# A change to a kernel

A Trainium2 kernel in raw Bass. Each change is traced through the code before it is run; then its result is given, and at the end why.

## The inputs

From the reference program:

~~~python
D_MODEL = 2048
BATCH = 1
SEQ = 512
DEPTH = 1
DEC_BATCH = 8
DEC_SEQ = 4
PAST_LEN = 4096
PAGE_SIZE = 128
N_META = 16
NORM_EPS = 1e-6
A_WIDTH = D_MODEL
A_HEAD = 64
A_HEADS = A_WIDTH // A_HEAD
DECAY_LORA = max(32, int(round(1.8 * D_MODEL ** 0.5 / 32)) * 32)
AAA_LORA = max(32, int(round(1.8 * D_MODEL ** 0.5 / 32)) * 32)
LNX_EPS = 64e-5
B_HEADS = 4
B_KDIM = D_MODEL // 2
B_VDIM = D_MODEL
B_HK = B_KDIM // B_HEADS
B_HV = B_VDIM // B_HEADS
GATE_LORA = 16
GATE_TAU = 16.0
CHUNK = 64
SHIFT_COLS = 3 * A_WIDTH + DECAY_LORA + AAA_LORA
SHIFT_SPLITS = (A_WIDTH, 2 * A_WIDTH, 3 * A_WIDTH, 3 * A_WIDTH + DECAY_LORA)
REST_SIZES = (A_WIDTH, B_KDIM, B_KDIM, B_VDIM, GATE_LORA, B_VDIM, D_MODEL, D_MODEL)
REST_SPLITS = tuple(int(i) for i in np.cumsum(REST_SIZES)[:-1])
N_COLS = SHIFT_COLS + sum(REST_SIZES)
kernel_name = "hybrid_rwkv7_gla_gated_decoder_step"
_drawn_inputs = setup_inputs
def setup_inputs(seed: int = 0) -> dict:
    key = jax.random.key(seed)
    ks = jax.random.split(key, 24)
    nrm = lambda k, s, sc: jax.random.normal(k, s, jnp.float32) * sc
    D = D_MODEL
    return {
        "x_prompt": nrm(ks[0], (BATCH, SEQ, D), 1.0),
        "x_sample": nrm(ks[1], (DEC_BATCH, DEC_SEQ, D), 1.0),
        "state_rwkv": nrm(ks[2], (DEPTH, DEC_BATCH, A_HEADS, A_HEAD, A_HEAD), 0.5),
        "state_shift": nrm(ks[3], (DEPTH, DEC_BATCH, SHIFT_COLS), 1.0),
        "state_gla": nrm(ks[4], (DEPTH, DEC_BATCH, B_HEADS, B_HK, B_HV), 1.0),
        "meta_tokens": nrm(ks[5], (N_META, D), 1.0),
        "norm_pre": 1.0 + nrm(ks[6], (DEPTH, D), 0.05),
        "w_in": nrm(ks[7], (DEPTH, D, N_COLS), D ** -0.5),
        "rwkv_mu": jax.random.uniform(ks[8], (DEPTH, SHIFT_COLS), jnp.float32, 0.0, 1.0),
        "rwkv_w0": jax.random.uniform(ks[9], (DEPTH, A_WIDTH), jnp.float32, -6.0, 0.0),
        "rwkv_w2": nrm(ks[10], (DEPTH, DECAY_LORA, A_WIDTH), DECAY_LORA ** -0.5),
        "rwkv_a0": nrm(ks[11], (DEPTH, A_WIDTH), 0.1),
        "rwkv_a2": nrm(ks[12], (DEPTH, AAA_LORA, A_WIDTH), AAA_LORA ** -0.5),
        "rwkv_k_k": 0.85 + nrm(ks[13], (DEPTH, A_WIDTH), 0.05),
        "rwkv_k_a": 1.0 + nrm(ks[14], (DEPTH, A_WIDTH), 0.05),
        "rwkv_r_k": nrm(ks[15], (DEPTH, A_HEADS, A_HEAD), 0.1),
        "rwkv_lnx_w": 1.0 + nrm(ks[16], (DEPTH, A_WIDTH), 0.05),
        "rwkv_lnx_b": nrm(ks[17], (DEPTH, A_WIDTH), 0.01),
        "gla_gk_w2": nrm(ks[18], (DEPTH, GATE_LORA, B_KDIM), GATE_LORA ** -0.5),
        "gla_gk_b": nrm(ks[19], (DEPTH, B_KDIM), 0.1),
        "gla_norm_w": 1.0 + nrm(ks[20], (DEPTH, B_HV), 0.05),
        "w_out": nrm(ks[21], (DEPTH, D, D), D ** -0.5),
        "norm_post": 1.0 + nrm(ks[22], (DEPTH, D), 0.05),
    }
def setup_inputs(seed=0):
    import zlib
    import numpy as np
    out = dict(_drawn_inputs(seed))
    spreads = {}
    factors = {'rwkv_lnx_b': 8.0}
    for name, (base, spread) in spreads.items():
        noise = np.random.default_rng([zlib.crc32(name.encode()), seed]).standard_normal(out[name].shape)
        drawn = base * np.exp(spread * noise) if base else spread * noise
        out[name] = __import__('jax').numpy.asarray(drawn.astype(out[name].dtype))
    for name, factor in factors.items():
        out[name] = (out[name] * factor).astype(out[name].dtype)
    return out
~~~

## The kernel

This version passes the check below. Parts that the changes do not touch are left out, as marked.

~~~python
from contextlib import ExitStack
from itertools import chain
import numpy as np
import concourse.bass as bass
from concourse import mybir
F32 = mybir.dt.float32
F32R = mybir.dt.float32r
I32 = mybir.dt.int32
ACT = mybir.ActivationFunctionType
ALU = mybir.AluOpType
MUL, ADD, SUB, MIN, MAX = ALU.mult, ALU.add, ALU.subtract, ALU.min, ALU.max
ds = bass.ds
P = 128
D = 2048
KT = D // P
META, SEQ, NSEQ, TS = 16, 512, 8, 4
TP = META + SEQ
T = TP + NSEQ * TS
TOK = T - META
HALF = T // 2
C = 64
# ... lines 22 to 27 stand in the diff
GN = GF + 1
HEAD, LORA, GLORA = 64, 96, 16
SHIFT = 3 * D + 2 * LORA
NPAIR = D // P
BH, BK_, BV = 4, 256, 512
# ... lines 33 to 40 left out
ZW = 1 + TP + NSEQ * (TS + 1)
DV, DS, DG = 55, 11, 5
DED = 2
DCV, DCS, DCG = 66, 24, 3
# ... lines 45 to 47 left out
        self.sem, self.name, self.per = ctx.enter_context(nc.semaphore(name)), name, per
        self.count = self.bias = 0
    def next(self, i):
        self.count += 1
        return self.at(i, self.count)
    def at(self, i, k):
        assert k + self.bias > 0, self.name
        return i * self.per + (k + self.bias)
# ... lines 56 to 59 left out
def build(nc, x_prompt, x_sample, state_rwkv, state_shift, state_gla, meta_tokens, norm_pre, w_in, rwkv_mu, rwkv_w0,
# ... lines 61 to 63 left out
    with ctx:
        def sb(name, shape, dt=F32):
            return ctx.enter_context(nc.sbuf_tensor(name, shape, dt))
        def sig(name, per=0):
            return Signal(ctx, nc, name, per)
        psum = ctx.enter_context(nc.psum_tensor("psum", [P, 8, 512], F32))
        bank = [psum[:, n, :] for n in range(8)]
# ... lines 71 to 75 left out
        ident = sb("ident", [P, P])
# ... lines 77 to 110 left out
        class Projection:
# ... lines 112 to 138 left out
            def steps(self, pe, i, t, width=P, first=0, tokens=HALF):
                for half in range(2):
                    cols = slice(first + half * tokens, first + (half + 1) * tokens)
                    for k in range(KT):
# ... lines 143 to 149 left out
                        mm = pe.matmul(out, lo, act_hi[:, k, cols], start=False, stop=(k == KT - 1))
# ... lines 151 to 158 left out
        ar = Arena()
# ... lines 160 to 166 left out
        a_pool, a_ones, a_eps = sig("a_pool"), sig("a_ident"), sig("a_eps")
        v_order, s_order = sig("a_vector"), sig("a_scalar")
        waited = sig("waited")
        rows_of = [P, P, P, P, LAST]
        with nc.Block() as block:
            @block.sync
            def _(sp):
# ... lines 174 to 185 left out
                for t, cols in enumerate(((3 * D, COL_GLO), (3 * D + LORA,))):
                    for half in range(2):
                        sp.wait_ge(pb.lo.sem, pb.lo.at(0, 2 * t - 1 + half))
                        for n, col in enumerate(cols):
                            width, rows = (GLORA if n else LORA), slice(half * D // 2, (half + 1) * D // 2)
# ... lines 191 to 193 left out
            def _(pool):
# ... lines 195 to 197 left out
                pool.affine_select(out=ident[:, :], in_=ident[:, :], compare_op=ALU.not_equal, fill=1.0, base=0,
                                   pattern=[[-1, P]], channel_multiplier=1).then_inc(a_ones.sem, 1)
# ... lines 200 to 311 left out
            def _(pe):
                pe.wait_ge(a_ones.sem, 1)
                for t in range(5):
                    n = rows_of[t]
                    pe.wait_ge(a_xs.sem, t + 1)
                    for g in range(4):
                        if t:
                            pe.wait_ge(a_lo.sem, 4 * (t - 1) + g + 1)
                        for k in range(4):
                            mm = pe.transpose(bank[g][:, k * P:k * P + n], x_in[t][0:n, (4 * g + k) * P:(4 * g + k + 1) * P],
# ... lines 322 to 332 left out
        def to_shift_buffer(eng, i, mine, proj, t, z, n=P, halves=(0, 1)):
# ... lines 334 to 341 left out
            nc.scalar.copy(z[0:n, 1 + HALF:1 + TP], bank[1][0:n, 0:TP - HALF]).then_inc(mine.sem, 1)
            eng.wait_ge(mine.sem, mine.next(i))
            nc.scalar.copy(shift_buffers(z)[0:n, :, 1:], bank[1][0:n, TP - HALF:HALF].rearrange("p (s t) -> p s t", s=NSEQ)).then_inc(proj.evacuated.sem, 1)
            eng.wait_ge(proj.evacuated.sem, proj.evacuated.next(i))
        def token_shift(eng, i, mine, z, out, mu, n=P, done=None, scratch=None):
# ... lines 347 to 349 left out
            eng.tensor_tensor(seqs(scratch)[0:n], z5[0:n, :, 0:TS], z5[0:n, :, 1:], SUB).then_inc(mine.sem, 1)
            eng.wait_ge(mine.sem, mine.next(i))
            eng.scalar_tensor_tensor(out=out[0:n, 0:TP], in0=scratch[0:n, 0:TP], scalar=mu, in1=z[0:n, 1:1 + TP],
                                          op0=MUL, op1=ADD).then_inc(mine.sem, 1)
            eng.wait_ge(mine.sem, mine.next(i))
            signal = done or mine
            eng.scalar_tensor_tensor(out=seqs(out)[0:n], in0=seqs(scratch)[0:n], scalar=mu, in1=z5[0:n, :, 1:],
                                          op0=MUL, op1=ADD).then_inc(signal.sem, 1)
            eng.wait_ge(signal.sem, signal.next(i))
        ar = Arena()
        zb_ = [ar(ZW) for _ in range(2)]
        scratch = ar(T)
        v_order, s_order, g_order = sig("b_vector"), sig("b_scalar"), sig("b_pool")
        seeded, shifted, saved = sig("b_seeded"), sig("b_shifted"), sig("b_saved")
        with nc.Block() as block:
            @block.gpsimd
            def _(pool):
                mine, i = g_order, 0
# ... lines 368 to 373 left out
                for t in range(2):
# ... lines 375 to 377 left out
                    pool.tensor_copy(shift_out[0:LORA, 48 + t, 1:9], shift_buffers(zb_[t])[0:LORA, :, TS]).then_inc(saved.sem, 1)
                    pool.wait_ge(saved.sem, saved.next(i))
            @block.scalar
            def _(act):
                mine, i = s_order, 0
                pb.split_hi(act, 0, mine, 1, widths[1], landed=48)
                for half in range(2):
                    act.wait_ge(pb.half.sem, pb.half.at(i, half + 1))
                    nc.scalar.copy(gate_low[:, half * HALF:(half + 1) * HALF], bank[half][LORA:LORA + GLORA, 0:HALF]).then_inc(mine.sem, 1)
# ... lines 387 to 405 left out
        ar = Arena()
# ... lines 407 to 411 left out
        v_rows = ar(GN, BV)
        qk = [ar(T) for _ in range(2)]
        exp_ = [ar(T) for _ in range(2)]
        q_s = exp_
        att = ar(GN, GC)
# ... lines 417 to 438 stand in the diff
        lora_first = ar.at - BK_
# ... lines 440 to 445 stand in the diff
            return own_signals[-1]
        scope = ctx.enter_context(ExitStack())
# ... lines 448 to 452 left out
        def load_rwkv(sp, i, t):
            col = TILES[t % 6] + t // 6 * P
            pd.load(sp, i, t, lambda h: w_in[0, h * D // 2:(h + 1) * D // 2, ds(i * P + col, P)])
        v_order, s_order, g_order = own("c_vector", DCV), own("c_scalar", DCS), own("c_pool", DCG)
        v_first, s_first = own("c_vector_first"), own("c_scalar_first")
        o_all = arena[:, o_first:o_first + 4 * T].rearrange("p (n t) -> p n t", n=4)
        gk_done, gk_x, gk_abs, gk_ln = own("c_gk_done", 2), own("c_gk_x", 2), own("c_gk_abs", 2), own("c_gk_ln", 2)
        level_diff, level_exp, level_ready = own("c_level_diff", 14), own("c_level_exp", 14), own("c_level_ready", 7)
        level_done, level_taken = own("c_level_done", 8), own("c_level_taken", 8)
        b_exp, kd_diff, kd_exp, kd_ready, kd_turned, kd_rows_ready = (own("c_" + n, 2) for n in (
            "b_exp", "kd_diff", "kd_exp", "kd_ready", "kd_turned", "kd_rows"))
# ... lines 464 to 470 stand in the diff
        rows8_done, v_8_ready, kd_8_ready, o_rows_done, o_rows_ready = (own("c_" + n, 1) for n in (
            "rows8_done", "v_8", "kd_8", "o_rows_done", "o_rows"))
# ... lines 473 to 480 stand in the diff
            n = T if level <= TS else TP if level <= TAIL else NF * C
            return x[:, 0:n].rearrange("p (n h u) -> p n h u", h=2, u=level // 2)
        def span_ends(x):
            return ((x[:, 0:GF * GC].rearrange("p (c t) -> p c t", c=GF), slice(0, GF)),
                    (x[:, GF * GC:TP].unsqueeze(1), slice(GF, GN)), (seqs(x), slice(GN, GN + NSEQ)))
# ... lines 486 to 489 left out
        with nc.Block() as block:
            @block.sync
            def _(sp):
                sp.sem_inc(pc.lo.sem, 2)
                def load(i, t):
                    n = t % 12
                    first, step, n = ((COL_K, BK_, n), (COL_Q, BK_, n - 2), (COL_V, BV, n - 4), (COL_ZB, BV, n - 8))[
# ... lines 497 to 510 left out
            def _(pool):
                def load_gate(at):
                    pool.dma_start(gk_w[LORA:LORA + GLORA, :], gla_gk_w2[0, :, at]).then_inc(load_gk.sem, 16)
                load_gate(slice(0, BK_))
                def load_lora(at):
                    for n, w in enumerate((rwkv_w2, rwkv_a2)):
                        pool.dma_start(lora_w[n][0:LORA, :], w[0, :, at]).then_inc(load_low.sem, 16)
                load_lora(slice(0, P))
# ... lines 519 to 530 stand in the diff
                            pool.affine_select(out=m, in_=m, compare_op=ALU.is_ge, fill=0.0, base=base,
                                               pattern=[[-sign * level, GC // level], [0, level // 2]], channel_multiplier=sign).then_inc(mine.sem, 1)
                            pool.wait_ge(mine.sem, mine.next(i))
                pool.memset(member_c, 1.0).then_inc(mine.sem, 1)
                pool.wait_ge(mine.sem, mine.next(i))
                pool.memset(pick, 0.0).then_inc(mine.sem, 1)
                pool.wait_ge(mine.sem, mine.next(i))
                pool.memset(place, 0.0).then_inc(mine.sem, 1)
# ... lines 539 to 549 stand in the diff
                    pool.wait_ge(mine.sem, mine.next(i))
                    pool.affine_select(out=place[rows], in_=place[rows], compare_op=ALU.not_equal, fill=1.0, base=0,
                                       pattern=[[-1, NSEQ * TS]], channel_multiplier=1).then_inc(mine.sem, 1)
# ... lines 553 to 555 left out
                pool.memset(v_rows[:, GF, :], 0.0).then_inc(mine.sem, 1)
# ... lines 557 to 559 left out
                pool.memset(span_start[:, 0:GF * GC].rearrange("p (c t) -> p c t", c=GF)[:, :, C:C + 1], 1.0).then_inc(mine.sem, 1)
# ... lines 561 to 565 left out
                for n in range(2):
                    pool.memset(q_tail[n], 0.0).then_inc(mine.sem, 1)
                    pool.wait_ge(mine.sem, mine.next(i))
                pool.sem_inc(stored.sem, 1)
                def head_of(i, last=False):
# ... lines 571 to 578 stand in the diff
                        pool.wait_ge(gk_done.sem, gk_done.at(i, 2))
                        pool.sem_inc(waited.sem, 1)
                        load_gate(ds(i * BK_ + BK_, BK_))
                    for n in range(2):
                        pool.wait_ge(q_s_ready.sem, q_s_ready.at(i, n + 1))
                        pool.sem_inc(waited.sem, 1)
                        pool.tensor_copy(q_tail[n][:, 0:TAIL], q_s[n][:, MAIN:TP]).then_inc(mine.sem, 1)
                        pool.wait_ge(mine.sem, mine.next(i))
                        pool.sem_inc(waited.sem, 1)
                        signal = tails_ready if n else mine
# ... lines 589 to 614 stand in the diff
                    pool.sem_inc(stored.sem, 1)
                    mine.close()
# ... lines 617 to 620 left out
            def _(act):
                act.sem_inc(pc.half.sem, 3)
                act.sem_inc(tail_root.sem, 1)
                activation, copy = nc.scalar.activation, nc.scalar.copy
# ... lines 625 to 667 left out
                def head_of(i, last=False):
# ... lines 669 to 759 left out
                    gate_of(3, 1)
                    if last:
# ... lines 762 to 768 stand in the diff
                            act.wait_ge(sq_added.sem, sq_added.at(i, n - 1))
                        activation(qk[min(n, 1)][:, 0:MAIN], o_g[n][:, 0:MAIN], ACT.Square).then_inc(squared.sem, 1)
# ... lines 771 to 773 left out
                    activation(exp_[0][:, 0:MAIN], bank[3], ACT.Sqrt, scale=16.0 / BV, bias=tiny[:, 3:4]).then_inc(root.sem, 1)
                    act.wait_ge(root.sem, root.next(i))
# ... lines 776 to 787 stand in the diff
                    activation(sq_tail[:, 0:4 * LAST].rearrange("p (n t) -> p n t", n=4), o_all[:, :, MAIN:T], ACT.Square).then_inc(tail_squared.sem, 1)
                    act.wait_ge(tail_squared.sem, tail_squared.next(i))
# ... lines 790 to 799 left out
                    activation(rs_tail, bank[3][:, 0:LAST], ACT.Sqrt, scale=16.0 / BV, bias=tiny[:, 3:4]).then_inc(tail_root.sem, 1)
# ... lines 801 to 808 left out
            def _(dve):
                tt, stt = dve.tensor_tensor, dve.scalar_tensor_tensor
# ... lines 811 to 815 left out
                def gate_scan(i, mine, head, n):
                    dve.wait_ge(gk_ln.sem, gk_ln.at(i, 2 * head + n + 1))
                    stt(out=exp_[n], in0=b_g[n], scalar=0.0, in1=qk[n], op0=MIN, op1=SUB).then_inc(mine.sem, 1)
                    dve.wait_ge(mine.sem, mine.next(i))
                    dve.tensor_tensor_scan(b_g[n], span_start, exp_[n], 0.0, MUL, ADD).then_inc(mine.sem, 1)
# ... lines 821 to 832 left out
                def head_of(i, last=False):
                    restart()
# ... lines 835 to 841 stand in the diff
                        dve.copy_predicated(att[:, 0:GF, :], bc(m, GF).bitcast(I32), bank[2].rearrange("p (c t) -> p c t", c=GF)).then_inc(signal.sem, 1)
                        dve.wait_ge(signal.sem, signal.next(i))
                        if w:
                            dve.sem_inc(waited.sem, 1)
                            dve.copy_predicated(att[0:w, GF, 0:w], m[0:w, 0:w].bitcast(I32), bank[3][0:w, 0:w]).then_inc(level_taken.sem, 1)
                            dve.wait_ge(level_taken.sem, level_taken.next(i))
                    def diff(level):
                        L = LEVELS[level]
                        for n in range(2):
                            b = blocks(b_g[n], L).rearrange("p n h u -> p n (h u)")
                            mid = b[:, :, L // 2 - 1:L // 2]
                            tt(blocks(exp_[n], L).rearrange("p n h u -> p n (h u)"), b, mid.to_broadcast(list(b.shape)), SUB).then_inc(level_diff.sem, 1)
                            dve.wait_ge(level_diff.sem, level_diff.next(i))
                    def factors(level):
                        L = LEVELS[level]
                        for n in range(2):
                            dve.wait_ge(level_exp.sem, level_exp.at(i, 2 * level + n - 1))
                            for h, x in enumerate((k_g[n], q_g[n])):
                                signal = level_ready if n and h else mine
                                tt(blocks(qk[n], L)[:, :, h, :], blocks(exp_[n], L)[:, :, h, :], blocks(x, L)[:, :, h, :], MUL).then_inc(signal.sem, 1)
                                dve.wait_ge(signal.sem, signal.next(i))
                    def rows(n):
# ... lines 864 to 870 left out
                    def gate(n, half):
                        dve.wait_ge(gate_tanh.sem, gate_tanh.at(i, 2 * n + half + 1))
                        pc.evacuated.count = 2 * (8 + n) + half
                        if half:
                            stt(out=gz_tail[:, n, :], in0=gz[n][:, MAIN:T], scalar=1.0, in1=bank[1][:, MAIN - HALF:HALF], op0=ADD, op1=MUL).then_inc(mine.sem, 1)
                            dve.wait_ge(mine.sem, mine.next(i))
                        cols = slice(HALF, MAIN) if half else slice(0, HALF)
                        stt(out=gz[n][:, cols], in0=gz[n][:, cols], scalar=1.0, in1=bank[half][:, 0:cols.stop - cols.start], op0=ADD, op1=MUL).then_inc(pc.evacuated.sem, 1)
                        dve.wait_ge(pc.evacuated.sem, pc.evacuated.next(i))
                    def state(c):
# ... lines 881 to 884 left out
                        for n in range(2):
                            signal = s_ready if n else mine
                            if c:
                                stt(out=gstate[c % 2][:, n, :], in0=gstate[(c - 1) % 2][:, n, :], scalar=ends[:, n, c:c + 1],
                                    in1=bank[b + n], op0=MUL, op1=ADD).then_inc(signal.sem, 1)
# ... lines 890 to 909 stand in the diff
                        stt(out=o, in0=o, scalar=params[:, NORM_W + n:NORM_W + n + 1], in1=exp_[0][:, 0:MAIN], op0=MUL, op1=MUL).then_inc(mine.sem, 1)
                        dve.wait_ge(mine.sem, mine.next(i))
                        tt(o, o, gz[n][:, 0:MAIN], MUL).then_inc(signal.sem, 1)
                        dve.wait_ge(signal.sem, signal.next(i))
                    def more(t):
                        if not last:
                            pc.split_lo(dve, i, mine, t)
                        elif t < 15:
# ... lines 918 to 962 left out
                    for n in range(2):
                        dve.wait_ge(kd_exp.sem, kd_exp.at(i, n + 1))
                        tt(qk[n], qk[n], k_g[n], MUL).then_inc(kd_ready.sem, 1)
# ... lines 966 to 977 left out
                    gate(3, 0)
                    state(3)
# ... lines 980 to 989 stand in the diff
                        tt(qk[0][:, 0:MAIN], qk[0][:, 0:MAIN], qk[1][:, 0:MAIN], ADD).then_inc(sq_added.sem, 1)
                        dve.wait_ge(sq_added.sem, sq_added.next(i))
                    seq_state(0)
                    seq_state(1)
                    dve.wait_ge(root.sem, root.at(i, 1))
# ... lines 995 to 1011 stand in the diff
                        for n in range(2):
                            gate_abs(i, 1, n)
# ... lines 1014 to 1020 left out
                    tt(gz_tail, gz_tail, params[:, NORM_W:NORM_W + 4].unsqueeze(2).to_broadcast([P, 4, LAST]), MUL).then_inc(mine.sem, 1)
# ... lines 1022 to 1030 left out
            def _(pe):
                pe.sem_inc(pc.evacuated.sem, 2)
                mm, tr = pe.matmul, pe.transpose
                def gate_logits(i, head, n):
# ... lines 1035 to 1043 stand in the diff
                    m.then_inc(gk_done.sem, 1)
                fill = pc.steps(pe, 0, 0)
                for _ in range(16):
                    next(fill)
                gate_logits(0, 0, 0)
                gate_logits(0, 0, 1)
                for _ in fill:
# ... lines 1051 to 1063 left out
                def head_of(i, last=False):
                    fill = chain(*(pc.steps(pe, i, t) for t in range(4, 12 if last else 16)), rwkv_tiles() if last else ())
                    def run(n):
                        for _ in range(n):
                            next(fill, None)
# ... lines 1069 to 1124 left out
                    kv = lambda n: slice(n * P, (n + 1) * P)
                    for c in range(GN):
# ... lines 1127 to 1133 left out
                        if c:
                            pe.wait_ge(s_ready.sem, s_ready.at(i, c))
                            pe.sem_inc(waited.sem, 1)
                        if c == GF:
                            break
                        if c >= 2:
                            pe.wait_ge(o_read.sem, o_read.at(i, c - 1))
                            pe.sem_inc(waited.sem, 1)
                        for n in range(4):
                            out = bank[2 + c % 2][:, n * GC:(n + 1) * GC]
                            if c:
                                for k in range(2):
                                    mm(out, gstate[(c - 1) % 2][:, k, kv(n)], q_s[k][:, c * GC:(c + 1) * GC], start=(k == 0), stop=False)
                            m = mm(out, v_rows[:, c, kv(n)], att[:, c, :], start=(c == 0), stop=True)
                        m.then_inc(o_done.sem, 1)
                        run(18)
# ... lines 1150 to 1158 stand in the diff
                    pe.sem_inc(waited.sem, 1)
                    pe.wait_ge(tails_ready.sem, tails_ready.at(i, 1))
                    pe.sem_inc(waited.sem, 1)
# ... lines 1162 to 1196 stand in the diff
                        mm(o8[n][:, TAIL:LAST], o_rows8[:, kv(n)], place, start=False, stop=False, skip_group_check=True)
                    for n in range(4):
                        m = mm(o8[n], v_rows[:, GF, kv(n)], att[:, GF, 0:LAST], start=False, stop=True, skip_group_check=True)
                    m.then_inc(o_done.sem, 1)
                    if not last:
                        gate_logits(i, 1, 0)
                        run(6)
                        gate_logits(i, 1, 1)
                        run(4)
                    pe.wait_ge(tail_squared.sem, tail_squared.at(i, 1))
                    pe.sem_inc(waited.sem, 1)
                    for n in range(4):
                        m = mm(bank[3][:, 0:LAST], ones, sq_tail[:, n * LAST:(n + 1) * LAST], start=(n == 0), stop=(n == 3))
                    m.then_inc(tail_summed.sem, 1)
                    for _ in fill:
                        pass
# ... lines 1213 to 1233 left out
        ar = Arena()
        ar.at = 2 * ZW
# ... lines 1236 to 1239 left out
        ar.at = early
# ... lines 1241 to 1243 left out
        ar.at = early
# ... lines 1245 to 1247 left out
        ar.at = middle
# ... lines 1249 to 1268 left out
        v_order, s_order, g_order = sig("d_vector", DV), sig("d_scalar", DS), sig("d_pool", DG)
# ... lines 1270 to 1285 left out
        y_state, y_ready, s_done, s_ready = sig("d_y_state", 1), sig("d_y_ready", 1), sig("d_s_done", NF), sig("d_s_ready", NF)
        uv8_ready = sig("d_uv8", 2)
        s8_done, s8_next = sig("d_s8_done", 1), sig("d_s8_next", 1)
        mean_done, centred, squared, var_done, root = sig("d_mean_done", 1), sig("d_centred", 1), sig("d_squared", 1), sig("d_var_done", 1), sig("d_root", 1)
        merged = sig("d_merged", 1)
        out_turned, out_read = sig("d_out_turned", 3), sig("d_out_read", 3)
        load_s8, load_ob = sig("d_load_s8", 16 * NSEQ), sig("d_load_ob", 16)
# ... lines 1293 to 1337 left out
        with nc.Block() as block:
# ... lines 1339 to 1349 left out
            def _(pool):
# ... lines 1351 to 1379 left out
                for half in range(2):
                    rows = slice(64 * half, 64 * half + 64)
                    for n in range(2):
                        m = causal[rows, n, :].rearrange("p (a t) -> p a t", a=2)
                        pool.affine_select(out=m, in_=m, compare_op=ALU.is_ge, fill=0.0, base=-1, pattern=[[1, 2], [1, C]],
                                           channel_multiplier=-1).then_inc(mine.sem, 1)
                        pool.wait_ge(mine.sem, mine.next(i))
                    for a in range(2):
                        m = causal[rows, 1, a * C:a * C + TAIL]
                        pool.affine_select(out=m, in_=m, compare_op=ALU.is_ge, fill=0.0, base=TAIL - 1, pattern=[[0, TAIL]],
                                           channel_multiplier=-1).then_inc(mine.sem, 1)
                        pool.wait_ge(mine.sem, mine.next(i))
                        m = causal[rows, 1, a * C + TAIL:(a + 1) * C].rearrange("p (g u) -> p g u", u=TS)
                        pool.affine_select(out=m, in_=m, compare_op=ALU.is_ge, fill=0.0, base=-TAIL,
                                           pattern=[[-TS, 12], [0, TS]], channel_multiplier=1).then_inc(mine.sem, 1)
# ... lines 1395 to 1403 left out
                for half in range(2):
                    rows = slice(64 * half, 64 * half + 64)
                    for n in range(2):
                        m = lower[rows, n, :]
                        pool.affine_select(out=m, in_=m, compare_op=ALU.is_ge, fill=0.0, base=-1, pattern=[[-1, C]],
                                           channel_multiplier=1).then_inc(mine.sem, 1)
                        pool.wait_ge(mine.sem, mine.next(i))
                    m = lower[rows, 1, 0:TAIL]
                    pool.affine_select(out=m, in_=m, compare_op=ALU.is_ge, fill=0.0, base=TAIL - 1, pattern=[[0, TAIL]],
                                       channel_multiplier=-1).then_inc(mine.sem, 1)
                    pool.wait_ge(mine.sem, mine.next(i))
                    m = lower[rows, 1, TAIL:C].rearrange("p (g u) -> p g u", u=TS)
                    pool.affine_select(out=m, in_=m, compare_op=ALU.is_ge, fill=0.0, base=TAIL + TS - 1,
                                       pattern=[[TS, 12], [0, TS]], channel_multiplier=-1).then_inc(mine.sem, 1)
# ... lines 1418 to 1873 left out
                    def run(n):
                        for _ in range(n):
                            next(fill, None)
# ... lines 1877 to 2079 left out
        ar = Arena()
# ... lines 2081 to 2087 left out
        v_order, s_order, a_order = sig("e_vector"), sig("e_scalar"), sig("e_scalar_loop", 6)
# ... lines 2089 to 2258 left out
        p_gla=(1, 1, BH, BK_, BV), s_rwkv=(1, NSEQ, 2 * NPAIR, HEAD, HEAD), s_shift=(1, NSEQ, SHIFT), s_gla=(1, NSEQ, BH, BK_, BV))
# ... lines 2260 to 2267 left out
~~~

## The check

Each version is built for the chip and then run in the instruction-level simulator with its race detector on. The run must end, and the outputs must be finite and agree with the reference within bounds. A version can fail by a data race, a semaphore race, a deadlock, NaN or inf, wrong values, a read of memory that it has not written, or a refusal by the build. The simulator fills memory that was never written with NaN and refuses most reads of bytes that still belong to an earlier tile.

## Change 1, to the kernel above

~~~diff
--- before.py
+++ after.py
@@ -22,6 +22,7 @@
 NC = 9
 NF = 8
 TAIL = TP - NF * C
+NPAIRS = NSEQ // 2
 LAST = T - NF * C
 GC = 128
 GF = 4
@@ -417,22 +418,22 @@
         kd_rows = ar(GN, BK_)
         span_start = ar(T)
         sq_tail = ar(BK_)
-        kd_seq = [sq_tail[0:64, n * P:(n + 1) * P] for n in range(2)]
-        kd_8 = ar(P)[0:64]
+        kd_pair = [sq_tail[:, n * P:(n + 1) * P] for n in range(2)]
+        kd_8 = ar(P)
         q_own = [arena[:, at:at + NSEQ * (NSEQ * TS + TS)].rearrange("p (s x) -> p s x", s=NSEQ)[:, :, 0:TS]
                  for at in (ar.at, ar.at + NSEQ * NSEQ * TS)]
         q_pad = ar(2, NSEQ, NSEQ * TS)
-        pick, place = ar(64)[0:LAST], ar(NSEQ * TS)[0:64]
+        pick, place = ar(P)[0:LAST], ar(NSEQ * TS)
         gstate = [ar(2, BV) for _ in range(2)]
-        sstate = [ar(2, BV) for _ in range(3)]
+        sstate = [ar(2, BV) for _ in range(3)] + [gstate[(GF - 1) % 2]]
         q_tail = [ar(LAST) for _ in range(2)]
         ends = ar(2, GN + NSEQ)
-        level_mask = ar(8, GC)
-        member_c = ar(NSEQ)
+        level_mask = ar(7, GC)
+        member_c = ar(NPAIRS)
         ones = ar(P)
         gz_tail = ar(4, LAST)
-        v_8 = exp_[1][0:64, 0:BV]
-        o_rows8 = qk[1][0:64, 0:BV]
+        v_8 = exp_[1][:, 0:BV]
+        o_rows8 = qk[1][:, 0:BV]
         rs_tail = ar(LAST)
         gk_w = ar(BK_)
         lora_w = [gk_w[:, n * P:(n + 1) * P] for n in range(2)]
@@ -440,6 +441,7 @@
         LEVELS = (1, 2, 4, 8, 16, 32, 64, 128)
         MAIN = NF * C
         LAST_HEAD = BH - 1
+        SEQ_BANKS = ((4, 5), (7, 3))
         own_signals = []
         def own(name, per=0):
             own_signals.append(Signal(scope, nc, name, per))
@@ -464,7 +466,8 @@
         q_s_ready, ends_ready, tails_ready = own("c_q_s", 2), own("c_ends", 2), own("c_tails", 1)
         v_turned, v_rows_ready = own("c_v_turned", 4), own("c_v_rows", 4)
         o_done, o_read, ds_done, s_ready = own("c_o_done", GN), own("c_o_read", GN), own("c_ds_done", GN), own("c_s_ready", GN)
-        kd_seq_ready, ds8_done, s8_next = (own("c_" + n, NSEQ) for n in ("kd_seq", "ds8_done", "s8_next"))
+        kd_pair_ready, ds8_done, s8_next = own("c_kd_pair", NPAIRS), own("c_ds8_done", NPAIRS), own("c_s8_next", NSEQ)
+        o8_begun = own("c_o8_begun", 1)
         gate_tanh = own("c_gate_tanh", 8)
         squared, sq_added, sq_summed, root, gates_used = own("c_squared", 4), own("c_squares_added", 3), own("c_square_summed", 1), own("c_root", 1), own("c_gates_used", 1)
         tail_squared, tail_summed, tail_root, merged = own("c_tail_squared", 1), own("c_tail_summed", 1), own("c_tail_root", 1), own("c_merged", 1)
@@ -473,8 +476,8 @@
         stored = own("c_stored", 1)
         stored.bias, tail_root.bias = 1, 1
         load_gk, load_low = sig("c_load_gk", 16), sig("d_load_low", 32)
-        load_s8 = [sig(f"c_load_state{n}", 16 * len(range(n, NSEQ, 3))) for n in range(3)]
-        store_s8 = [sig(f"c_store_state{n}", 16 * len(range(n, NSEQ, 3))) for n in range(3)]
+        load_s8 = [own(f"c_load_state{n}", 16 * NSEQ // 4) for n in range(4)]
+        store_s8 = [own(f"c_store_state{n}", 16 * NSEQ // 4) for n in range(4)]
         store_ob, store_p = sig("c_store_ob", 64), sig("c_store_p", 16)
         masks = own("c_masks")
         def blocks(x, level):
@@ -519,12 +522,9 @@
                 mine, i = masks, 0
                 pool.memset(level_mask, 0.0).then_inc(mine.sem, 1)
                 pool.wait_ge(mine.sem, mine.next(i))
-                m = level_mask[:, 0, :]
-                pool.affine_select(out=m, in_=m, compare_op=ALU.not_equal, fill=1.0, base=0, pattern=[[-1, GC]], channel_multiplier=1).then_inc(mine.sem, 1)
-                pool.wait_ge(mine.sem, mine.next(i))
                 for n, level in enumerate(LEVELS):
                     if n:
-                        m = level_mask[:, n, :].rearrange("p (n h u) -> p n h u", h=2, u=level // 2)[:, :, 1, :]
+                        m = level_mask[:, n - 1, :].rearrange("p (n h u) -> p n h u", h=2, u=level // 2)[:, :, 1, :]
                         pool.memset(m, 1.0).then_inc(mine.sem, 1)
                         pool.wait_ge(mine.sem, mine.next(i))
                         for sign, base in ((1, 0), (-1, level // 2 - 1)):
@@ -539,11 +539,11 @@
                 pool.wait_ge(mine.sem, mine.next(i))
                 pool.memset(q_pad, 0.0).then_inc(mine.sem, 1)
                 pool.wait_ge(mine.sem, mine.next(i))
-                for n in range(2):
+                for n in range(4):
                     rows = slice(32 * n, 32 * n + 32)
-                    for sign, base in ((1, 0), (-1, TS - 1)):
+                    for sign, base in ((1, -TS * (n // 2)), (-1, TS * (n // 2) + TS - 1)):
                         pool.affine_select(out=member_c[rows], in_=member_c[rows], compare_op=ALU.is_ge, fill=0.0, base=base,
-                                           pattern=[[-sign * TS, NSEQ]], channel_multiplier=sign).then_inc(mine.sem, 1)
+                                           pattern=[[-sign * 2 * TS, NPAIRS]], channel_multiplier=sign).then_inc(mine.sem, 1)
                         pool.wait_ge(mine.sem, mine.next(i))
                     pool.affine_select(out=pick[:, rows], in_=pick[:, rows], compare_op=ALU.not_equal, fill=1.0, base=-TAIL,
                                        pattern=[[-1, NSEQ * TS]], channel_multiplier=1).then_inc(mine.sem, 1)
@@ -571,8 +571,8 @@
                     restart()
                     mine = g_order
                     def load_state(s):
-                        pool.dma_start(sstate[s % 3], state_gla[0, s, ds(i, 1)].rearrange("h (n k) v -> k (h n) v", n=2)).then_inc(
-                            load_s8[s % 3].sem, 16)
+                        pool.dma_start(sstate[s % 4], state_gla[0, s, ds(i, 1)].rearrange("h (n k) v -> k (h n) v", n=2)).then_inc(
+                            load_s8[s % 4].sem, 16)
                     for s in range(3):
                         load_state(s)
                     if not last:
@@ -589,26 +589,29 @@
                         pool.tensor_copy(q_own[n], seqs(q_s[n])).then_inc(signal.sem, 1)
                         pool.wait_ge(signal.sem, signal.next(i))
                         pool.sem_inc(waited.sem, 1)
+                    pool.wait_ge(o8_begun.sem, o8_begun.at(i, 1))
+                    pool.sem_inc(waited.sem, 1)
+                    pool.wait_ge(s_ready.sem, s_ready.at(i, GN))
+                    pool.sem_inc(waited.sem, 1)
+                    load_state(3)
+                    pool.dma_start(p_gla[0, 0, ds(i, 1)].rearrange("h (n k) v -> k (h n) v", n=2), gstate[GF % 2]).then_inc(store_p.sem, 16)
                     for s in range(NSEQ):
                         pool.wait_ge(s8_next.sem, s8_next.at(i, s + 1))
                         pool.sem_inc(waited.sem, 1)
-                        pool.dma_start(s_gla[0, s, ds(i, 1)].rearrange("h (n k) v -> k (h n) v", n=2), sstate[s % 3]).then_inc(
-                            store_s8[s % 3].sem, 16)
-                        if s == 0:
-                            pool.wait_ge(s_ready.sem, s_ready.at(i, GN))
-                            pool.sem_inc(waited.sem, 1)
-                            pool.dma_start(p_gla[0, 0, ds(i, 1)].rearrange("h (n k) v -> k (h n) v", n=2), gstate[GF % 2]).then_inc(store_p.sem, 16)
-                        elif s < NSEQ - 2:
-                            pool.wait_ge(store_s8[(s - 1) % 3].sem, store_s8[(s - 1) % 3].at(i, 16 * ((s - 1) // 3 + 1)))
-                            pool.sem_inc(waited.sem, 1)
-                            load_state(s + 2)
+                        pool.dma_start(s_gla[0, s, ds(i, 1)].rearrange("h (n k) v -> k (h n) v", n=2), sstate[s % 4]).then_inc(
+                            store_s8[s % 4].sem, 16)
+                        if s in (1, 3):
+                            for before in (s - 1, s):
+                                pool.wait_ge(store_s8[before].sem, store_s8[before].at(i, 16))
+                                pool.sem_inc(waited.sem, 1)
+                                load_state(before + 4)
                     pool.wait_ge(merged.sem, merged.at(i, 1))
                     pool.sem_inc(waited.sem, 1)
                     for n in range(4):
                         pool.dma_start(ob_dram[ds(4 * i + n, 1)].rearrange("a p t -> (a p) t"), o_g[n]).then_inc(store_ob.sem, 16)
                     pool.wait_ge(store_p.sem, store_p.at(i, 16))
                     pool.sem_inc(waited.sem, 1)
-                    for n in range(3):
+                    for n in range(4):
                         pool.wait_ge(store_s8[n].sem, store_s8[n].at(i, store_s8[n].per))
                         pool.sem_inc(waited.sem, 1)
                     pool.wait_ge(store_ob.sem, store_ob.at(i, 64))
@@ -762,7 +765,7 @@
                         act.sem_inc(pd.half.sem, 2)
                     more(13)
                     act.wait_ge(rows8_done.sem, rows8_done.at(i, 1))
-                    copy(v_8, bank[6][0:64]).then_inc(v_8_ready.sem, 1)
+                    copy(v_8, bank[6]).then_inc(v_8_ready.sem, 1)
                     act.wait_ge(v_8_ready.sem, v_8_ready.next(i))
                     for n in range(4):
                         if n >= 2:
@@ -776,12 +779,12 @@
                     next_tile(12, 1)
                     more(14)
                     next_tile(13, 0)
+                    act.wait_ge(o_rows_done.sem, o_rows_done.at(i, 1))
+                    copy(o_rows8, bank[6]).then_inc(o_rows_ready.sem, 1)
+                    act.wait_ge(o_rows_ready.sem, o_rows_ready.next(i))
                     next_tile(13, 1)
                     more(15)
                     next_tile(14, 0)
-                    act.wait_ge(o_rows_done.sem, o_rows_done.at(i, 1))
-                    copy(o_rows8, bank[6][0:64]).then_inc(o_rows_ready.sem, 1)
-                    act.wait_ge(o_rows_ready.sem, o_rows_ready.next(i))
                     act.wait_ge(o_done.sem, o_done.at(i, GN))
                     copy(o_all[:, :, MAIN:T], bank[2][:, 0:4 * LAST].rearrange("p (n t) -> p n t", n=4)).then_inc(o_read.sem, 1)
                     act.wait_ge(o_read.sem, o_read.next(i))
@@ -835,7 +838,7 @@
                     mine = v_order
                     def take(level):
                         dve.wait_ge(level_done.sem, level_done.at(i, level + 1))
-                        m = level_mask[:, level, :]
+                        m = level_mask[:, level - 1, :] if level else ident[:, :]
                         w = LAST if LEVELS[level] <= TS else TAIL if LEVELS[level] <= TAIL else 0
                         dve.sem_inc(waited.sem, 1)
                         signal = mine if w else level_taken
@@ -890,20 +893,20 @@
                             else:
                                 dve.tensor_copy(gstate[0][:, n, :], bank[b + n]).then_inc(signal.sem, 1)
                             dve.wait_ge(signal.sem, signal.next(i))
-                    def seq_rows(s):
-                        if s > 1:
-                            dve.wait_ge(ds8_done.sem, ds8_done.at(i, s - 1))
-                        dve.tensor_scalar(kd_seq[s % 2], kd_8, member_c[0:64, s:s + 1], None, MUL).then_inc(kd_seq_ready.sem, 1)
-                        dve.wait_ge(kd_seq_ready.sem, kd_seq_ready.next(i))
+                    def pair_rows(p):
+                        if p > 1:
+                            dve.wait_ge(ds8_done.sem, ds8_done.at(i, p - 1))
+                        dve.tensor_scalar(kd_pair[p % 2], kd_8, member_c[:, p:p + 1], None, MUL).then_inc(kd_pair_ready.sem, 1)
+                        dve.wait_ge(kd_pair_ready.sem, kd_pair_ready.next(i))
                     def seq_state(s):
-                        dve.wait_ge(ds8_done.sem, ds8_done.at(i, s + 1))
+                        dve.wait_ge(ds8_done.sem, ds8_done.at(i, s // 2 + 1))
                         for n in range(2):
                             signal = s8_next if n else mine
-                            stt(out=sstate[s % 3][:, n, :], in0=sstate[s % 3][:, n, :], scalar=ends[:, n, GN + s:GN + s + 1],
-                                in1=bank[4 + n], op0=MUL, op1=ADD).then_inc(signal.sem, 1)
+                            stt(out=sstate[s % 4][:, n, :], in0=sstate[s % 4][:, n, :], scalar=ends[:, n, GN + s:GN + s + 1],
+                                in1=bank[SEQ_BANKS[s % 2][n]], op0=MUL, op1=ADD).then_inc(signal.sem, 1)
                             dve.wait_ge(signal.sem, signal.next(i))
-                        if s + 2 < NSEQ:
-                            seq_rows(s + 2)
+                        if s in (1, 3):
+                            pair_rows(s // 2 + 2)
                     def merge(n):
                         signal = gates_used if n == 3 else mine
                         o = o_g[n][:, 0:MAIN]
@@ -980,10 +983,10 @@
                     state(4)
                     gate(3, 1)
                     dve.wait_ge(rows8_done.sem, rows8_done.at(i, 1))
-                    dve.tensor_copy(kd_8, bank[7][0:64, 0:P]).then_inc(kd_8_ready.sem, 1)
+                    dve.tensor_copy(kd_8, bank[7][:, 0:P]).then_inc(kd_8_ready.sem, 1)
                     dve.wait_ge(kd_8_ready.sem, kd_8_ready.next(i))
-                    seq_rows(0)
-                    seq_rows(1)
+                    pair_rows(0)
+                    pair_rows(1)
                     more(13)
                     for n in range(1, 4):
                         dve.wait_ge(squared.sem, squared.at(i, n + 1))
@@ -995,17 +998,17 @@
                     dve.reciprocal(exp_[0][:, 0:MAIN], exp_[0][:, 0:MAIN]).then_inc(mine.sem, 1)
                     dve.wait_ge(mine.sem, mine.next(i))
                     seq_state(2)
+                    seq_state(3)
                     merge(0)
                     merge(1)
                     more(14)
-                    seq_state(3)
+                    seq_state(4)
+                    seq_state(5)
                     merge(2)
                     merge(3)
-                    seq_state(4)
-                    seq_state(5)
                     seq_state(6)
+                    seq_state(7)
                     more(15)
-                    seq_state(7)
                     more(16)
                     if not last:
                         dve.wait_ge(o_done.sem, o_done.at(i, GN))
@@ -1035,9 +1038,9 @@
                     if n == 0:
                         pe.wait_ge(load_gk.sem, load_gk.at(i, 16 * head + 16))
                         pe.sem_inc(waited.sem, 1)
-                    elif head:
-                        pe.wait_ge(s8_next.sem, s8_next.at(i, NSEQ))
-                        pe.sem_inc(waited.sem, 1)
+                        if head:
+                            pe.wait_ge(s8_next.sem, s8_next.at(i, NSEQ))
+                            pe.sem_inc(waited.sem, 1)
                     for half in range(2):
                         m = mm(bank[6 - 2 * n + half][:, 0:HALF], gk_w[LORA:LORA + GLORA, n * P:(n + 1) * P], gate_low[:, half * HALF:(half + 1) * HALF],
                                start=True, stop=True)
@@ -1150,9 +1153,9 @@
                     run(4)
                     pe.wait_ge(s_ready.sem, s_ready.at(i, GF))
                     pe.sem_inc(waited.sem, 1)
-                    mm(bank[6][0:64], pick, v_rows[0:LAST, GF, :], start=True, stop=True)
-                    for n in range(2):
-                        m = mm(bank[7][32 * n:32 * n + 32, 0:P], pick[:, 32 * n:32 * n + 32], kd_rows[0:LAST, GF, kv(n)], start=True, stop=True)
+                    mm(bank[6], pick, v_rows[0:LAST, GF, :], start=True, stop=True)
+                    for n in range(4):
+                        m = mm(bank[7][32 * n:32 * n + 32, 0:P], pick[:, 32 * n:32 * n + 32], kd_rows[0:LAST, GF, kv(n % 2)], start=True, stop=True)
                     m.then_inc(rows8_done.sem, 1)
                     run(6)
                     pe.wait_ge(o_read.sem, o_read.at(i, GF - 1))
@@ -1162,35 +1165,46 @@
                     o8 = [bank[2][:, n * LAST:(n + 1) * LAST] for n in range(4)]
                     for n in range(4):
                         for k in range(2):
-                            mm(o8[n], gstate[(GF - 1) % 2][:, k, kv(n)], q_tail[k], start=(n == 0 and k == 0), stop=False, skip_group_check=True)
+                            m = mm(o8[n], gstate[(GF - 1) % 2][:, k, kv(n)], q_tail[k], start=(n == 0 and k == 0), stop=False, skip_group_check=True)
+                    m.then_inc(o8_begun.sem, 1)
                     pe.wait_ge(v_8_ready.sem, v_8_ready.at(i, 1))
                     pe.sem_inc(waited.sem, 1)
-                    for s in range(NSEQ):
-                        pe.wait_ge(load_s8[s % 3].sem, load_s8[s % 3].at(i, 16 * (s // 3 + 1)))
+                    for p in range(NPAIRS):
+                        for s in (2 * p, 2 * p + 1):
+                            pe.wait_ge(load_s8[s % 4].sem, load_s8[s % 4].at(i, 16 * (s // 4 + 1)))
+                            pe.sem_inc(waited.sem, 1)
+                        for odd in range(2):
+                            for n in range(2):
+                                at, s = 32 * (2 * odd + n), 2 * p + odd
+                                m = mm(bank[6][at:at + 32], q_pad[:, n, s, :], sstate[s % 4][:, n, :], start=(p == 0), stop=(p == NPAIRS - 1))
+                        if p == NPAIRS - 1:
+                            m.then_inc(o_rows_done.sem, 1)
+                        pe.wait_ge(kd_pair_ready.sem, kd_pair_ready.at(i, p + 1))
                         pe.sem_inc(waited.sem, 1)
-                        for n in range(2):
-                            m = mm(bank[6][32 * n:32 * n + 32], q_pad[:, n, s, :], sstate[s % 3][:, n, :], start=(s == 0), stop=(s == NSEQ - 1))
-                        if s == NSEQ - 1:
-                            m.then_inc(o_rows_done.sem, 1)
-                        pe.wait_ge(kd_seq_ready.sem, kd_seq_ready.at(i, s + 1))
-                        pe.sem_inc(waited.sem, 1)
-                        if s:
-                            pe.wait_ge(s8_next.sem, s8_next.at(i, s))
+                        if p:
+                            pe.wait_ge(s8_next.sem, s8_next.at(i, 2 * p))
                             pe.sem_inc(waited.sem, 1)
                         else:
                             pe.wait_ge(s_ready.sem, s_ready.at(i, GN))
                             pe.sem_inc(waited.sem, 1)
-                        for n in range(2):
-                            rows = slice(32 * n, 32 * n + 32)
-                            m = mm(bank[4 + n], kd_seq[s % 2][rows], v_8[rows], start=True, stop=True)
+                            pe.wait_ge(o_read.sem, o_read.at(i, GF))
+                            pe.sem_inc(waited.sem, 1)
+                        if p == 1:
+                            pe.wait_ge(root.sem, root.at(i, 1))
+                            pe.sem_inc(waited.sem, 1)
+                        for odd in range(2):
+                            for n in range(2):
+                                rows = slice(32 * (2 * odd + n), 32 * (2 * odd + n) + 32)
+                                m = mm(bank[SEQ_BANKS[odd][n]], kd_pair[p % 2][rows], v_8[rows], start=True, stop=True)
                         m.then_inc(ds8_done.sem, 1)
-                        if s == 1:
+                        run(10)
+                        if p == 0:
                             pe.wait_ge(sq_added.sem, sq_added.at(i, 3))
                             pe.sem_inc(waited.sem, 1)
-                            pe.wait_ge(o_read.sem, o_read.at(i, GF))
+                            pe.wait_ge(s8_next.sem, s8_next.at(i, 2))
                             pe.sem_inc(waited.sem, 1)
                             mm(bank[3], ones, qk[0][:, 0:MAIN], start=True, stop=True).then_inc(sq_summed.sem, 1)
-                        run(9)
+                        run(8)
                     pe.wait_ge(o_rows_ready.sem, o_rows_ready.at(i, 1))
                     pe.sem_inc(waited.sem, 1)
                     for n in range(4):
~~~

### Trace

1. Hunks in order.
- Constants: `NPAIRS` = 4.
- Arena: `kd_pair` is two [128,128] slices of `sq_tail`; `kd_8`, `place`, `v_8`, `o_rows8` grow to 128 partitions; `pick` to 128 columns; `sstate` gains a fourth slot, `gstate[1]`; `level_mask` 8→7; `member_c` has 4 columns.
- `SEQ_BANKS = ((4, 5), (7, 3))`.
- Signals: `kd_pair_ready`, `ds8_done` count 4, `s8_next` 8, new `o8_begun`; `load_s8`/`store_s8` have four members of 32 per head.
- Pool: masks, four-slot loads and stores, the p_gla store moved.
- Act: 128-row copies, `o_rows8` copy moved earlier.
- DVE: `ident` for level 0, `pair_rows`, `seq_state` on new banks, new order.
- PE: the `s8_next` wait in `gate_logits` moves to n = 0; four-group products; the pair loop.

2. Space. `pick` +64, `level_mask` −128, `member_c` −4 words: a net fall of 272 bytes per partition. Users of `lora_first` in phase D are left out.

3. Masks. In group n, `member_c` column p keeps x with x − 8p − 4(n//2) ≥ 0 and −x + 8p + 4(n//2) + 3 ≥ 0. Group 0, p = 0 keeps x = 0..3; group 2, p = 0 keeps 4..7; group 3, p = 3 keeps 28..31. That is sequence 2p + odd. `level_mask[:, n - 1]` is written for n = 1..7 and `take` reads `level - 1`; level 0 reads `ident`, which is 128×128 fp32 ones on the diagonal, written in the first block. These agree.

4. New rows. Is any of the 128 rows unwritten? `mm(bank[6], pick, ...)` has M = 128; the `range(4)` products fill bank 7 quadrants 0, 32, 64, 96, with k half n % 2. `v_8` and `kd_8` are copied whole. `o_rows8` comes from bank 6 where `at = 32 * (2 * odd + n)` reaches all four quadrants. `place` is memset whole before its selects. All are written. Start partitions 96 with 32 rows fit the tile positions the Trainium skill's page "TensorE: Matmul & The Clock Gate" lists.

5. Values. For p = 0, even s = 0 accumulates in quadrants 0 and 32 and s = 1 in 64 and 96; `start=(p == 0)` clears only its own quadrant. Each stationary `q_pad[:, n, s, :]` has zero columns for other sequences, and `place` with K = 128 adds the four groups. The sum over both k halves and all sequences is kept.

6. Slot 3. Does `load_state(3)` overwrite a live `gstate[1]`? The o8 products read it and end in `o8_begun`; `state(4)` reads it and ends in `s_ready` at GN = 5. Pool waits for both. Later slots: s = 1 waits for stores 0 and 1 at 16, then loads 4 and 5; s = 3 waits for stores 2 and 3, then loads 6 and 7. PE waits `load_s8[s % 4]` at 16 and then 32. Pool ends by waiting for all four stores at 32. Ordered, with no two DMAs in flight on one semaphore.

7. Cycle hunt. p = 0 needs loads 0 and 1, `pair_rows(0)`, `s_ready` GN and `o_read` GF. DVE then needs `ds8_done` 1 for `seq_state(0)`, and its `sq_added` work comes first. PE waits `sq_added` 3 and `s8_next` 2 before the sum; DVE gives both before it waits for `root`. p = 1 waits `root`, given by Act after `sq_summed`. `pair_rows(2)` after `seq_state(1)` waits `ds8_done` 1; `pair_rows(3)` waits 2. p = 2 waits `s8_next` 4, and p = 3 waits 6, which `seq_state(5)` gives.

8. Act now waits `o_rows_done` before `next_tile(13, 1)` and `more(15)`; DVE does `more(15)` after `seq_state(7)`. Could the fill on PE need these before p = 3? Per pair 18 steps run, 72 in all as before, but o_rows_done now comes after 54 of them, not 63, which is earlier for PE. The earlier `run` counts and `next_tile` are left out, so the index cannot be formed; no cycle is shown.

9. `o_rows8` is `qk[1]`. The last `sq_added` reads `qk[1]`, and PE passed `sq_added` 3 at p = 0, before `o_rows_done`. The earlier copy is safe. `v_8` in `exp_[1]` does not meet `root` in `exp_[0]`.

10. Bank 7: `kd_8` is read out of it before `pair_rows`, and PE waits `kd_pair_ready`. In a non-last head, `gate_logits(i, 1, 0)` writes banks 6 and 7; the moved wait at n = 0 for `s8_next` 8 covers the reads of 7, and also those of 3, 4 and 5.

11. Bank 3 at the start: p = 0 writes it after `o_read` GF; `seq_state(1)` reads it; the square sum waits `s8_next` 2; Act reads it into `root`; p = 1 waits `root`. Closed.

12. Bank 3 at the end: p = 3 writes `bank[SEQ_BANKS[1][1]]`, bank 3, and raises `ds8_done` to 4. DVE reads it in the second instruction of `seq_state(7)`, which raises `s8_next` to 8. The next PE write there is `mm(bank[3][:, 0:LAST], ones, sq_tail..., start=(n == 0)...)`, after `pe.wait_ge(tail_squared.sem, tail_squared.at(i, 1))`. Which wait orders it behind DVE's read? In a non-last head it is step 10's wait. In the last head `if not last:` skips both `gate_logits` calls, so that wait is absent.

13. Other paths to that write in the last head. `o_rows_ready` comes from Act after `o_rows_done`, before the p = 3 state products. `tail_squared` comes from Act after `o_done` GN and its own copy; both signals come from PE and Act. The last visible `s8_next` wait on PE is 6. PE's fill waits on DVE splits, but for `last` the `elif t < 15` in `more` leaves `more(15)` and `more(16)` without that work, and `more(14)` precedes `seq_state(4)`. Act's hidden `next_tile` and `more` bodies could hold a DVE wait, but nothing printed after `seq_state(7)` signals one.

14. Distance. After `s8_next` 6, DVE has `merge(2)`, `merge(3)` (six operations), `seq_state(6)` and then `seq_state(7)`; PE has the products, up to 18 fill steps, the o8 group and Act's short copy and square. Time alone separates them. The Trainium skill's PSUM page says two engines on one bank and quadrant at once collide without hardware arbitration; here the write could also destroy state increments before they are read. Previously the sequences used banks 4 and 5 only, so the tail sum needed no such wait.

15. Weighing. Masks, slots, row groups and the non-last heads close. The exposed place is bank 3 in the last head: DVE's `seq_state(7)` read against PE's tail sum, with no printed wait between. A race report is forecast; the remaining doubt lies in left-out fill and tile waits, which might order the two.

Verdict before the run: it fails with a data race (chance of passing: 36 in 100).

### Result

The version failed with a data race.

~~~text
PsumBankConflict: PSUM bank conflict (core 0): PE WRITE(psum) and the earlier DVE READ(psum) both use PSUM bank 3, partitions 0-31, and nothing orders them: the earlier instruction is DVE instruction #703 and engine PE is only synchronized with DVE instructions through #695.
Prior Instruction I-3616 : DVE TensorScalarPtr wait:S[c_vector]>=257 out=[dt.float32@arena_set+16592:[[21897, 128], [1, 512]]] in=[dt.float32@arena_set+16592:[[21897, 128], [1, 512]], dt.float32@arena_set+20297:[[21897, 128], [1, 1]], dt.float32@psum_set+1536:[[4096, 128], [1, 512]]] op0=AluOpType.mult reverse0=False op1=AluOpType.add reverse1=False apply_transpose=False is_tensor_scalar_addr=False is_scalar_tensor_tensor=True is_tensor_tensor_scan=False negate_second_output=False  update:S[c_s8_next]++1
Current Instruction I-7116 :  PE Matmult out=[dt.float32@psum_set+1536:[[4096, 128], [1, 48]]] in=[dt.float32@arena_set+14000:[[21897, 128], [1, 48]], dt.float32@arena_set+21198:[[21897, 128], [1, 128]]] start_tensor_calc=True stop_tensor_calc=False tile_size=(128, 128) tile_position=(0, 0) 
~~~

## Trying a fix

Steps 12 and 13 found this fault. DVE #703, which updates S[c_s8_next], is the bank 3 half of `seq_state(7)`; I-7116, with 48 columns, is the first tail sum product. PE is synchronized only through DVE #695, so the last head needs the eighth `s8_next` before that product.

~~~diff
--- before.py
+++ after.py
@@ -1218,4 +1218,6 @@
                         gate_logits(i, 1, 1)
                         run(4)
+                    pe.wait_ge(s8_next.sem, s8_next.at(i, NSEQ))
+                    pe.sem_inc(waited.sem, 1)
                     pe.wait_ge(tail_squared.sem, tail_squared.at(i, 1))
                     pe.sem_inc(waited.sem, 1)
~~~

The eighth `s8_next` rises on the reported read itself, so the tail sum now follows it in every head. In other heads the wait repeats the one in `gate_logits`. No cycle shows: `seq_state(7)` needs `ds8_done` 4, already issued by PE, and between `s8_next` 6 and 8 the printed DVE lines need no later PE work. The counts stay 8 per head and no space is used. What remains is a second fault hidden by the first. Chance of passing: 85 in 100.

The patched version stopped with an error in the simulator.

~~~text
RuntimeError: Attempt to update semaphore #202 d_s_done but it's being used by a software dma
~~~

### A second try, on top of the first

The run got past the bank 3 report; the first fault is gone and another shows. Semaphore #202 is `d_s_done`, a phase D compute signal, on a number that the simulator still counts as software DMA's. Change 1 moved `load_s8` and `store_s8`, raised by `pool.dma_start`, from `sig` to `own`, which allocates in `scope`. Likely `scope` closes after this block and `d_s_done` inherits one of their numbers. The other printed Pool DMA signals, `load_gk`, `load_low`, `store_ob` and `store_p`, are `sig`. The slot signals must be `sig` too. Eight would hold two more than the old six, and the left-out count may leave no room. Each slot strictly alternates load and store, so one `sig` per slot serves both: 16 after the load, 32 after its store, 48, then 64 per head.

~~~diff
--- before.py
+++ after.py
@@ -477,6 +477,6 @@
         stored.bias, tail_root.bias = 1, 1
         load_gk, load_low = sig("c_load_gk", 16), sig("d_load_low", 32)
-        load_s8 = [own(f"c_load_state{n}", 16 * NSEQ // 4) for n in range(4)]
-        store_s8 = [own(f"c_store_state{n}", 16 * NSEQ // 4) for n in range(4)]
+        load_s8 = [sig(f"c_load_state{n}", 32 * NSEQ // 4) for n in range(4)]
+        store_s8 = load_s8
         store_ob, store_p = sig("c_store_ob", 64), sig("c_store_p", 16)
         masks = own("c_masks")
@@ -603,5 +603,5 @@
                         if s in (1, 3):
                             for before in (s - 1, s):
-                                pool.wait_ge(store_s8[before].sem, store_s8[before].at(i, 16))
+                                pool.wait_ge(store_s8[before].sem, store_s8[before].at(i, 32))
                                 pool.sem_inc(waited.sem, 1)
                                 load_state(before + 4)
@@ -1172,5 +1172,5 @@
                     for p in range(NPAIRS):
                         for s in (2 * p, 2 * p + 1):
-                            pe.wait_ge(load_s8[s % 4].sem, load_s8[s % 4].at(i, 16 * (s // 4 + 1)))
+                            pe.wait_ge(load_s8[s % 4].sem, load_s8[s % 4].at(i, 32 * (s // 4) + 16))
                             pe.sem_inc(waited.sem, 1)
                         for odd in range(2):
~~~

Four lasting signals keep DMA numbers away from phase D and are fewer than the six before change 1. Each store is issued behind `s8_next`, which follows PE's load wait; each reload follows Pool's wait for 32; the next head follows the wait for 64. No uncounted increment can race, and no two DMAs share a signal in flight. The total is 256 after four heads. Left-out uses of these signals and later phases remain the risk. Chance of passing: 80 in 100.

The patched version passed the check.

The pass confirms both repairs together in the simulator; the patched version was not run on a chip. It cures both faults. The tail sum can no longer overlap `seq_state(7)` in the last head; elsewhere the wait repeats the one in `gate_logits`. Loads and stores of a slot give up separate signals. That `scope` closes there, that `d_s_done` took the number of a slot signal, and that eight lasting signals may lack room are inferred from left-out lines. Change 1 ran with eight in `scope`; no run shown has eight made with `sig`.

## Why change 1 failed

The deciding rule, order between two engines on one bank and quadrant, stands in the first message and in the Trainium skill's PSUM page. That page has the chip unarbitrated, with wrong reads on overlap, and the write could also replace unread increments. Actual overlap on a chip: not run. 

The second fault has its own rule: compute may not update a semaphore that the simulator still counts as software DMA's. The second message enforces it; what a chip does there was not run, and the Trainium skill's page "DMA: Bandwidth & Descriptors" asks for a dedicated semaphore. Before the change `sig` kept the slot signals in `ctx`, outside the scope of phase C.

The trace in hindsight. The forecast race was right. Steps 12 and 13 decided it: the read in `seq_state(7)`, the wait skipped in the last head, and 6 as PE's last `s8_next` value.

Step 14 is false in "`merge(2)`, `merge(3)` (six operations)": each prints two, so four, which is what makes 703 − 695 = 8 come out.

The space and fill numbers hold on recount: 272 bytes, 72 fill steps, 54 against 63.

Steps 1 and 6 counted the slot signals and their waits but passed over their move from `sig` to `own`, where the second fault lay. Step 15 is therefore false in saying that the slots close: their DMAs are ordered, but their signals were not safe.

Steps 8 and 13 leaned on left-out `next_tile`, `more` and fill bodies. The first message settles step 13's doubt, since PE is synchronized only through #695. Step 8's cycle doubt is settled in the simulator, because the patched version ran to the end.

To carry over. When a change moves products to another PSUM bank, list every later access by another engine to the same bank and quadrants, and find what orders it after the last use. Do this separately for the final iteration, where a branch such as `if not last:` may skip the only such wait. When it moves a DMA signal to a shorter scope, ask what may get its number next.
